# A change to a kernel

A Trainium2 kernel in raw Bass. Each change is traced through the code before it is run; then its result is given, and at the end why.

## The inputs

From the reference program:

~~~python
D_MODEL = 2048
BATCH = 1
SEQ = 256
DEPTH = 1
CHUNK = 64
N_MEM = 256
POOL_WINDOWS = (2, 4, 8, 16)
POOL_GROUPS = len(POOL_WINDOWS)
POOL_WIDTH = D_MODEL
POOL_GROUP_DIM = POOL_WIDTH // POOL_GROUPS
SSD_EXPAND = 2
SSD_INNER = SSD_EXPAND * D_MODEL
SSD_HEAD_DIM = 64
SSD_HEADS = SSD_INNER // SSD_HEAD_DIM
SSD_GROUPS = 8
SSD_STATE = 128
SSD_CONV = 4
SSD_CONV_DIM = SSD_INNER + 2 * SSD_GROUPS * SSD_STATE
N_BRANCH = 2
IN_COLS = POOL_WIDTH + SSD_INNER + SSD_CONV_DIM + SSD_HEADS + N_BRANCH * D_MODEL
X_HEADS = 4
X_HEAD_DIM = 128
X_WIDTH = X_HEADS * X_HEAD_DIM
D_FF = 5632
EPS = 1e-6
kernel_name = "hybrid_pool_ssd_macaron_sandwich_block"
~~~

The reference program's inputs, by name, type and shape:

~~~text
x: float32 [1, 256, 2048]
mem: float32 [1, 256, 2048]
ffn1_pre_g: float32 [1, 2048]
ffn1_w1: float32 [1, 2048, 5632]
ffn1_w3: float32 [1, 2048, 5632]
ffn1_w2: float32 [1, 5632, 2048]
ffn1_post_g: float32 [1, 2048]
mix_pre_g: float32 [1, 2048]
w_in: float32 [1, 2048, 16448]
b_gate: float32 [1, 4096]
pool_w: float32 [1, 4, 512, 512]
pool_scale: float32 [1, 2048]
w_pool_out: float32 [1, 2048, 2048]
conv_w: float32 [1, 4, 6144]
conv_b: float32 [1, 6144]
dt_bias: float32 [1, 64]
a_log: float32 [1, 64]
d_skip: float32 [1, 64]
ssd_norm_g: float32 [1, 4096]
w_ssd_out: float32 [1, 4096, 2048]
w_mix_out: float32 [1, 2048, 2048]
mix_post_g: float32 [1, 2048]
xattn_pre_g: float32 [1, 2048]
mem_norm_g: float32 [1, 2048]
w_q: float32 [1, 2048, 512]
w_k: float32 [1, 2048, 512]
w_v: float32 [1, 2048, 512]
w_xo: float32 [1, 512, 2048]
xattn_post_g: float32 [1, 2048]
ffn2_pre_g: float32 [1, 2048]
ffn2_w1: float32 [1, 2048, 5632]
ffn2_w3: float32 [1, 2048, 5632]
ffn2_w2: float32 [1, 5632, 2048]
ffn2_post_g: float32 [1, 2048]
~~~

## The kernel

This version passes the check below. Parts that the changes do not touch are left out, as marked.

~~~python
from contextlib import ExitStack
import concourse.bass as bass
from concourse import mybir
ALU = mybir.AluOpType
ACT = mybir.ActivationFunctionType
F32 = mybir.dt.float32
F32R = mybir.dt.float32r
BF16 = mybir.dt.bfloat16
AX = mybir.AxisListType
P = 128
RING = 4
AHEAD = 3
CK = 2
NCOL = 512
# ... lines 15 to 21 left out
def hybrid_block(nc, x, mem, ffn1_pre_g, ffn1_w1, ffn1_w3, ffn1_w2, ffn1_post_g, mix_pre_g, w_in, b_gate,
# ... lines 23 to 26 left out
    _, S, D = x.shape
# ... lines 28 to 33 left out
    T = S // P
    KD = D // P
    M = NCOL // P
    NJ = D // NCOL
    NP = DFF // NCOL
    CD = KD // CK
    CF = DFF // P // CK
# ... lines 41 to 47 stand in the diff
    def plan(name, chunks):
        start = jobs[names[-1]][1] + jobs[names[-1]][2] if names else 0
        jobs[name] = (len(names), start, chunks)
        names.append(name)
    def plan_ffn(f):
        for j in range(NP):
            plan(("gate", f, j), CD)
            plan(("up", f, j), CD)
# ... lines 56 to 113 left out
    def use(k, name):
        return areas[k].index(name) + 1
# ... lines 116 to 119 left out
    def pre_use(k, name):
        return [n for n in splits[k] if n[0][:3] == "pre"].index(name) + 1
    with ExitStack() as ctx:
        def at(name, kb, shape, dt=F32):
            return nc.alloc_sbuf_tensor_at(name, shape, dt, offset=BASE + int(kb * KB))
        raw = at("raw", 0, [P, RING, CK, NCOL])
        wh = at("wh", 16, [P, RING, CK, NCOL], F32R)
        wl = at("wl", 32, [P, RING, CK, NCOL], F32R)
        res = at("res", 48, [P, T, D])
        uh = at("uh", 64, [P, KD, S], F32R)
        ul = at("ul", 80, [P, KD, S], F32R)
# ... lines 131 to 143 stand in the diff
        F = at("F", 184, [P, T, D])
        mixh = at("mixh", 96, [P, KD, S], F32R)
        mixl = at("mixl", 112, [P, KD, S], F32R)
        poolh = at("poolh", 128, [P, M, S], F32R)
        pooll = at("pooll", 132, [P, M, S], F32R)
        pool_x = at("pool_x", 148, [P, M, S])
# ... lines 150 to 164 left out
        E = at("E", 140, [P, HPG, 2 * P])
# ... lines 166 to 200 left out
        V = at("V", 148, [P, T, NCOL])
# ... lines 202 to 230 left out
        J = ctx.enter_context(nc.psum_tensor("J", [P, 2, T, NCOL], F32))
        A = ctx.enter_context(nc.psum_tensor("A", [P, 2, T, NCOL], F32))
# ... lines 233 to 239 left out
        def sem(name):
            return ctx.enter_context(nc.semaphore(name))
# ... lines 242 to 245 left out
        used = sem("used")
# ... lines 247 to 250 left out
        t_moved = [sem("t_moved0"), sem("t_moved1")]
# ... lines 252 to 270 left out
        x_form_high = sem("x_form_high")
        x_form_low = sem("x_form_low")
        formed = sem("formed")
        form_high = sem("form_high")
        form_low = sem("form_low")
# ... lines 276 to 330 left out
        half_squares = sem("half_squares")
        v_moved = sem("v_moved")
        attended = sem("attended")
        o_high = sem("o_high")
        o_low = sem("o_low")
        stored = sem("stored")
# ... lines 337 to 349 stand in the diff
            return per * ((NP - 1) * f + o) + n
        def kept_count(f, blocks):
            return NP * f + 1 + blocks
        def column_two(f, which):
            return slot((which, f, 0)) == 1
# ... lines 355 to 390 left out
        def _(sp):
            chunk = [0]
            def load(src, i=None, per=0, view=None, top=False):
                c = chunk[0]
# ... lines 395 to 401 left out
                chunk[0] += 1
# ... lines 403 to 406 left out
            def load_x(k):
                xs = x[0].rearrange("(t p) d -> p t d", p=P)
                if k == 0:
                    c = slice(0, NCOL // 2)
                    sp.dma_start(res[:, :, c], xs[:, :, c]).then_inc(x_first, 16)
                elif k in (1, 2, 4, 5):
                    q = {1: 0, 2: 1, 4: 2, 5: 3}[k]
                    c = slice(q * NCOL + (NCOL // 2 if q == 0 else 0), (q + 1) * NCOL)
                    sp.dma_start(res[:, :, c], xs[:, :, c]).then_inc(x_loaded[q], 16)
            def ffn(f, w1, w3, w2, first_ahead=lambda k: None):
# ... lines 417 to 421 left out
                with sp.Fori(0, (NP - 1) // 2) as i:
                    for o in range(2):
                        chunk[0] = pair_chunk(f, o)
                        col = bass.ds(i * (2 * NCOL) + (1 + o) * NCOL, NCOL)
                        for which, k in pair_order(f):
                            load(panel((w1 if which == "gate" else w3)[0], k, col), i, 2 * PAIR, top=(k == 0))
                chunk[0] = first(("down", f, 0))
# ... lines 429 to 432 left out
                chunk[0] = end(("down", f, NJ - 1))
# ... lines 434 to 482 left out
        def _(pool):
# ... lines 484 to 522 left out
            pool.wait_ge(used, end(("down", 0, NJ - 1)))
# ... lines 524 to 531 left out
            pool.wait_ge(t_moved[1], use(1, "csT"))
# ... lines 533 to 566 left out
            pool.wait_ge(used, end(("ssd_out", NJ - 1)))
# ... lines 568 to 582 left out
        def _(pe):
            chunk = [0]
# ... lines 585 to 594 left out
            def token_chunks(name, xh, xl, ks, last_k, i=None, per=0, before=None, over=False, begin=lambda k, t: k == 0):
                o = tok(slot(name))
                for k in ks:
# ... lines 598 to 610 left out
                    for kk in range(CK):
                        for t in range(T):
                            a = xh[:, k * CK + kk, t * P:(t + 1) * P]
                            mm = nc.tensor.matmul(o[:, t], a, wl[:, r, kk], start=False,
                                                  stop=(over or k == last_k) and kk == CK - 1, skip_group_check=over)
                    mm.then_inc(used, 1)
            def last_by_half(name, xh, xl, n):
                o = tok(slot(name))
                held = [(k, take()) for k in range(n - HALVES[name], n)]
                for t in range(T):
                    for k, r in held:
                        for kk in range(CK):
# ... lines 623 to 625 left out
                            mm = nc.tensor.matmul(o[:, t], a, wl[:, r, kk], start=False, stop=(k == n - 1 and kk == CK - 1))
                        if t == T - 1:
                            mm.then_inc(used, 1)
                    if t == 0:
                        mm.then_inc(half_done, 1)
            def feature_chunks(name, xh, xl, ks, last_k, i=None, per=0, before=None):
                o = feat(slot(name))
                for k in ks:
# ... lines 634 to 636 left out
                    for kk in range(CK):
                        a, b = xh[:, k * CK + kk], xl[:, k * CK + kk]
                        for m in range(M):
# ... lines 640 to 643 left out
                            mm = nc.tensor.matmul(o[:, m], l, a, start=False,
                                                  stop=(k == last_k and kk == CK - 1), skip_group_check=True)
                    mm.then_inc(used, 1)
            def claim_area(k, name, i=None, per=1):
                n = use(k, name) - 1
                if n >= 1:
                    pe.wait_ge(t_moved[k], lin(n, i, per))
# ... lines 651 to 653 left out
            def pass_chunk(name, n, k, order, feature=False, after_first=lambda: None):
# ... lines 655 to 661 left out
                for p, which in enumerate(order):
                    if which == "low_x" and k % 2 == 0:
                        pe.wait_ge(half_low[a], pre_use(a, area_name))
                    elif which == "low_x":
                        pe.wait_ge(t_moved[a], use(a, area_name))
                    elif which == "low_w":
                        pe.wait_ge(low, c + 1)
                    xs = ul if which == "low_x" else uh
                    ws = wl if which == "low_w" else wh
                    for kk in range(CK):
                        begin = k == 0 and kk == 0 and p == 0
                        if feature:
                            for m in range(M):
                                mm = nc.tensor.matmul(feat(slot(name))[:, m], ws[:, r, kk, m * P:(m + 1) * P], xs[:, k * CK + kk],
                                                      start=(begin and m % 2 == 0), stop=False, skip_group_check=True)
                        else:
                            for t in range(T):
                                mm = nc.tensor.matmul(tok(slot(name))[:, t], xs[:, k * CK + kk, t * P:(t + 1) * P], ws[:, r, kk],
                                                      start=begin, stop=False)
                    if p == 0:
                        after_first()
                mm.then_inc(used, 1)
# ... lines 684 to 691 left out
            def turn_res(n, qs):
                for q in qs:
# ... lines 694 to 697 left out
                    claim_area(q % 2, (f"pre{n}", q))
                    turn(q % 2, res[:, :, q * NCOL:(q + 1) * NCOL])
            def turn_half(n, t, q):
                pe.wait_ge(res_ready, updated(n, t, q))
                if t == 0:
                    claim_area(q % 2, (f"pre{n}", q))
# ... lines 704 to 714 left out
            def after_halves(name, n, feature=False):
                idle = J[:, slot(name), 1, 0:P]
# ... lines 717 to 728 left out
            def pre_wait(n):
                def before(k):
                    if k % 2 == 0:
                        q = k // 2
                        pe.wait_ge(t_moved[q % 2], use(q % 2, (f"pre{n}", q)))
                return before
            def turn_rows():
                pe.wait_ge(rows_loaded, 16 * 9)
                widths = (P, 96, 96, 48)
                for n, wd in enumerate(widths):
                    tr = nc.tensor.transpose(J[:, 1, 0, sum(widths[:n]):sum(widths[:n + 1])], rows[0:wd, n, :], ident[0:wd, 0:wd])
                tr.then_inc(cols_ready, 1)
            def ffn(f):
                def turn_hidden():
                    pe.wait_ge(evacuated[slot(("up", f, 0))], moved(("up", f, NP - 1)))
                    claim_area(0, ("hidden", f, NP - 1))
                    turn(0, hid)
                def pair():
                    chunk[0] = first(("gate", f, 0))
                    claim(("gate", f, 0))
                    n = {0: 0, 1: 3}[f]
                    if f == 0:
                        pass_chunk(("gate", f, 0), n, 0, X_FIRST, after_first=lambda: turn_x_half(1))
                        turn_res(n, (1,))
                        pass_chunk(("gate", f, 0), n, 1, X_FIRST)
                        pass_chunk(("gate", f, 0), n, 2, X_FIRST)
                        turn_res(n, (2,))
                        pass_chunk(("gate", f, 0), n, 3, X_FIRST)
                        turn_res(n, (3,))
                        turn_rows()
                    else:
                        after_halves(("gate", f, 0), n)
                    token_chunks(("gate", f, 0), uh, ul, range(4, CD), CD - 1, before=pre_wait(n))
                    if f == 0:
                        pe.wait_ge(cols_ready, 4)
                    claim(("up", f, 0))
                    token_chunks(("up", f, 0), uh, ul, range(CD), CD - 1)
                def product(bank, sh, sl, th, tl, begin, end):
                    nc.tensor.matmul(bank, sl, th, start=begin, stop=False, skip_group_check=True)
                    nc.tensor.matmul(bank, sh, th, start=False, stop=False, skip_group_check=True)
                    return nc.tensor.matmul(bank, sh, tl, start=False, stop=end, skip_group_check=True)
# ... lines 770 to 775 stand in the diff
                    pe.wait_ge(high, lin(c + 1, i, per))
                    pe.wait_ge(low, lin(c + 1, i, per))
                    mm = product(A[:, 0, 0], uh[:, k, t0], ul[:, k, t0], wh[:, r1, 0], wl[:, r1, 0], begin, end)
                    if end:
                        mm.then_inc(products, 1)
# ... lines 781 to 787 stand in the diff
                        for which in ("gate", "up"):
                            s = slot((which, f, 0))
                            pe.wait_ge(evacuated[s], lin(moved((which, f, 0)) + o, i, 2))
                    product(J[:, 0, 0], uh[:, k + 1, t0], ul[:, k + 1, t0], wh[:, r1, 1], wl[:, r1, 1], begin, end).then_inc(used, 1)
# ... lines 792 to 798 stand in the diff
                            return k == SU and t == 1 and column_two(f, which)
                        token_chunks((which, f, 0), uh, ul, ks, CD - 1, i, 2 * PAIR, over=True, begin=begin)
# ... lines 801 to 821 stand in the diff
                chunk[0] = first(("down", f, 0))
                for j in range(NJ):
                    name = ("down", f, j)
                    claim(name)
                    before = split_wait if j == 0 else None
                    token_chunks(name, hidh, hidl, range(2), CF - 1, before=before)
# ... lines 828 to 830 left out
                    pe.wait_ge(t_moved[0], use(0, ("hidden", f, NP - 1)))
# ... lines 832 to 835 left out
                chunk[0] = end(("down", f, NJ - 1))
            pe.wait_ge(fill_ready, 1)
            fill(J[:, 1, 1, 0:P], ones, 7)
            pe.wait_ge(ident_loaded, 16)
            pe.wait_ge(first_row_loaded, 16)
            nc.tensor.transpose(J[:, 0, 0, 0:KD], rows[0:KD, 0, :], ident[0:KD, 0:KD]).then_inc(cols_ready, 1)
            turn_x_half(0)
            fill(J[:, 1, 1, 0:P], ident, 6)
# ... lines 844 to 854 left out
            o = J[0:HEADS, slot("dt"), 0, 0:S]
            wdh = wh[:, r].rearrange("p k n -> p (k n)").rearrange("p (k n) -> p k n", n=HEADS)
            wdl = wl[:, r].rearrange("p k n -> p (k n)").rearrange("p (k n) -> p k n", n=HEADS)
            for k in range(KD):
                nc.tensor.matmul(o, wdh[:, k], ul[:, k], start=(k == 0), stop=False)
                nc.tensor.matmul(o, wdh[:, k], uh[:, k], start=False, stop=False)
                mm = nc.tensor.matmul(o, wdl[:, k], uh[:, k], start=False, stop=(k == KD - 1))
            mm.then_inc(used, 1)
# ... lines 863 to 891 left out
            with pe.Fori(0, NJ) as j:
                chunk[0] = first(("gate_a", 0))
# ... lines 894 to 897 left out
            chunk[0] = first("C0")
            token_job("C0")
            def cb(half, pair):
                pe.wait_ge(bc_silu, 2 * half + 2)
                claim_area(1, ("cb", 2 * half + pair))
                for q in range(2):
                    m = 2 * pair + q
                    nc.tensor.matmul(A[:, 1, q, 0:S], bT[:, m, 0:P], cT[:, m, :], start=True, stop=True)
                    mm = nc.tensor.matmul(A[:, 1, q, S:S + P], bT[:, m, P:S], cT[:, m, P:S], start=True, stop=True)
                mm.then_inc(t_ready[1], 1)
# ... lines 908 to 914 left out
            def ssd(i=None):
                pe.wait_ge(w_ready, lin(GROUPS, i, 1) if i is None else i)
                pe.wait_ge(xdt_ready, lin(GROUPS, i, 1) if i is None else i)
                pe.wait_ge(t_moved[0], use(0, ("mid", GROUPS - 1)) - 1 if i is None else lin(use(0, ("mid", 0)) - 3, i, 2))
                nc.tensor.matmul(A[:, 0, 0], mid[:], Xrem[:], start=True, stop=True).then_inc(t_ready[0], 1)
                pe.wait_ge(t_moved[1], use(1, ("Y", GROUPS - 1)) - 1 if i is None else lin(use(1, ("Y", 0)) - 2, i, 1))
                for h in range(HPG):
                    c = slice(h * HEAD_DIM, (h + 1) * HEAD_DIM)
                    nc.tensor.matmul(A[:, 1, 0, c], E[:, h, 0:P], Xdt[:, 0, c], start=True, stop=True)
                    mm = nc.tensor.matmul(A[:, 1, 1, c], E[:, h, P:2 * P], Xdt[:, 1, c], start=True, stop=True)
                mm.then_inc(t_ready[1], 1)
            def turn_x(i=None):
                pe.wait_ge(xc_silu, GROUPS if i is None else i)
                n = use(0, ("xT", 0)) - 1
                pe.wait_ge(t_moved[0], n + 2 * (GROUPS - 1) if i is None else lin(n - 2, i, 2))
# ... lines 930 to 973 left out
            for j in range(NJ):
# ... lines 975 to 977 left out
                for k in range(CD):
                    if j == 0 and k == 3:
                        turn_merged(NJ - 1)
                    if j == 0 and k == CD - 2:
                        pe.wait_ge(t_moved[0], use(0, ("merged", NJ - 1)))
# ... lines 983 to 996 left out
            for t in range(T):
                claim_area(t, f"score{t}")
                for h in range(X_HEADS):
                    mm = nc.tensor.matmul(area(t)[:, h], qT[:, h, t * P:(t + 1) * P], kT[:, h], start=True, stop=True)
                mm.then_inc(t_ready[t], 1)
# ... lines 1002 to 1011 left out
            for mt in range(T):
                pe.wait_ge(t_moved[mt], use(mt, f"probT{mt}"))
            for mt in range(T):
                pe.wait_ge(v_moved, mt + 1)
                for h in range(X_HEADS):
                    mm = nc.tensor.matmul(feat(slot("attend"))[:, h], V[:, mt, h * P:(h + 1) * P], probT[:, mt, h],
                                          start=(mt == 0 and h % 2 == 0), stop=(mt == T - 1), skip_group_check=True)
                    if mt == T - 1 and h % 2 == 1:
                        mm.then_inc(attended, 1)
            for j in range(NJ):
# ... lines 1022 to 1025 left out
                if j == 0:
# ... lines 1027 to 1035 left out
                    for kk in range(CK):
                        for t in range(T):
                            mm = nc.tensor.matmul(o[:, t], ol[:, kk, t * P:(t + 1) * P], wh[:, r, kk], start=False, stop=False)
                    mm.then_inc(used, 1)
# ... lines 1040 to 1047 left out
        def _(act):
# ... lines 1049 to 1051 left out
            def split(c, i=None, per=0, kks=slice(0, CK)):
                r = c % RING
                act.wait_ge(loaded[r], lin(16 * (c // RING + 1), i, 16 * per // RING))
                if i is not None or c >= RING:
                    act.wait_ge(used, lin(c - RING + 1, i, per))
                nc.scalar.activation(wh[:, r, kks], raw[:, r, kks], ACT.Copy).then_inc(high, 1)
# ... lines 1058 to 1066 left out
            def done(i=None, per=0):
                act.wait_ge(used, lin(at_chunk[0], i, per))
            def first_split(r):
                act.wait_ge(loaded[r], 16)
                nc.scalar.activation(wh[:, r], raw[:, r], ACT.Copy).then_inc(high, 1)
# ... lines 1072 to 1087 left out
            def last_squares(name, factor):
# ... lines 1089 to 1093 left out
                for t in range(T):
                    if t == 0:
                        act.wait_ge(half_done, half(name))
                    else:
                        act.wait_ge(used, end(name))
# ... lines 1099 to 1107 left out
            def split_area(k, name, gain, dst):
                act.wait_ge(t_ready[k], use(k, name))
                area_high(k, gain, dst, range(M))
            def area_high(k, gain, dst, ms):
                for m in ms:
                    a = nc.scalar.activation(dst[:, m], area(k)[:, m], ACT.Copy, scale=cols[:, gain + m:gain + m + 1])
                    if m % 2 == 1:
                        a.then_inc(t_high[k], 1)
            def pre_high(n, q):
                split_area(q % 2, (f"pre{n}", q), G_COL[f"pre{n}"] + q * M, uh[:, q * M:(q + 1) * M])
# ... lines 1118 to 1151 left out
            def ffn(f):
                c0 = first(("gate", f, 0))
                gate, up = ("gate", f, 0), ("up", f, 0)
                def silu(gates):
                    for t in range(T):
                        a = nc.scalar.activation(hid[:, t], gates[:, t], ACT.Silu, scale=sr_u[:, t:t + 1])
                    a.then_inc(evacuated[slot(gate)], 1)
                def keep_hidden(i, o):
                    act.wait_ge(hid_loaded, lin(256 * pair_count(f, o, 1, 1), i, 512))
                    for t in range(T):
                        a = nc.scalar.activation(in_blocks(H[:, bass.ds(i * (2 * M) + o * M, M), t * P:(t + 1) * P]), hraw_blocks(t), ACT.Copy)
                    a.then_inc(hid_kept, 1)
                def last_high():
                    act.wait_ge(t_ready[0], use(0, ("hidden", f, NP - 1)))
                    nc.scalar.activation(hidh[:, (NP - 1) * M:NP * M], area(0), ACT.Copy).then_inc(t_high[0], 1)
                def down_split(n):
                    act.wait_ge(hid_kept, kept_count(f, n * CK // M + 1))
                    nc.scalar.activation(hidh[:, n * CK:(n + 1) * CK], H[:, n * CK:(n + 1) * CK], ACT.Copy).then_inc(down_high, 1)
                def pair():
                    to(c0 + CD)
                    act.wait_ge(normed, {0: 1, 1: 4}[f])
# ... lines 1173 to 1183 stand in the diff
                    split(c, i, per)
                    between()
                    form_split(u, 1, i, o)
                    split(c + 1, i, per, slice(1, CK))
                def formed_pair(i, o):
                    c, per = pair_chunk(f, o), 2 * PAIR
                    def last_silu():
                        act.wait_ge(used, lin(c - PAIR + GATE_END, i, per))
                        silu(tok(slot(gate)))
                    formed_unit(0, i, o, last_silu)
# ... lines 1194 to 1204 stand in the diff
                    for o in range(2):
                        formed_pair(i, o)
                d0 = first(("down", f, 0))
                at_chunk[0] = d0 - AHEAD
                advance()
                act.wait_ge(used, d0 - PAIR + GATE_END)
                silu(tok(slot(gate)))
# ... lines 1212 to 1225 left out
                for j in range(NJ - 1):
# ... lines 1227 to 1230 left out
                    else:
                        act.wait_ge(evacuated[slot(("up", f, 0))], moved(("up", f, NP - 1)))
# ... lines 1233 to 1240 left out
            def tokens_out(name, dst, i=None, per=0):
                n = f_number(name)
                act.wait_ge(used, lin(end(name), i, per))
                if n >= 1 or i is not None:
                    act.wait_ge(f_turned, lin(n, i, 1))
                for t in range(T):
                    a = nc.scalar.activation(dst[:, t], tok(slot(name))[:, t], ACT.Copy, scale=sr_u[:, t:t + 1])
# ... lines 1248 to 1262 left out
            act.wait_ge(t_moved[1], use(1, "dt"))
# ... lines 1264 to 1269 left out
            def pool_high(g):
                act.wait_ge(pooled_ready, g + 1)
                if g >= 1:
                    act.wait_ge(used, end(f"pw{g - 1}"))
                nc.scalar.activation(poolh[:], win_a[:], ACT.Copy).then_inc(pooled_high, 1)
            def pool_mixed(g):
                to(end(f"pw{g}"))
                done()
                for m in range(M):
                    c = PS_COL + g * M + m
                    a = nc.scalar.activation(mixh[:, g * M + m], feat(slot(f"pw{g}"))[:, m], ACT.Copy, scale=cols[:, c:c + 1])
# ... lines 1281 to 1334 left out
            def finish_z(g0, i=None):
                act.wait_ge(used, lin(end(("z", g0)), i, 2 * CD))
# ... lines 1337 to 1343 left out
            def x_copy(g0, i=None):
                act.wait_ge(t_ready[0], lin(use(0, ("xT", g0)), i, 2))
                nc.scalar.activation(X[:], A[:, 0], ACT.Copy).then_inc(t_moved[0], 1)
# ... lines 1347 to 1409 left out
            for j in range(NJ):
# ... lines 1411 to 1417 left out
                else:
                    to(nxt + 3)
                    act.wait_ge(t_ready[0], use(0, ("merged", j)))
                    nc.scalar.activation(uh[:, j * M:(j + 1) * M], area(0), ACT.Copy).then_inc(t_high[0], 1)
# ... lines 1422 to 1446 left out
            nc.scalar.activation(k_raw[:], tok(slot("k")), ACT.Copy).then_inc(evacuated[slot("k")], 1)
# ... lines 1448 to 1456 left out
            nc.scalar.activation(qT[:], feat(slot("q")), ACT.Copy).then_inc(evacuated[slot("q")], 1)
# ... lines 1458 to 1467 left out
            for mt in range(T):
                act.wait_ge(t_ready[mt], use(mt, f"probT{mt}"))
                nc.scalar.activation(probT[:, mt], area(mt), ACT.Copy).then_inc(t_moved[mt], 1)
            to(end("v"))
            act.wait_ge(half_done, half("v"))
            nc.scalar.activation(V[:, 0], tok(slot("v"))[:, 0], ACT.Copy).then_inc(v_moved, 1)
            done()
            nc.scalar.activation(V[:, 1], tok(slot("v"))[:, 1], ACT.Copy).then_inc(v_moved, 1)
            act.wait_ge(v_moved, T)
            act.sem_inc(evacuated[slot("v")], 1)
            for b in range(2):
                act.wait_ge(attended, b + 1)
                nc.scalar.activation(oh[:, 2 * b:2 * b + 2], feat(slot("attend"))[:, 2 * b:2 * b + 2], ACT.Copy).then_inc(o_high, 1)
# ... lines 1481 to 1493 left out
        def _(dve):
# ... lines 1495 to 1501 left out
            def split(c, i=None, per=0, kks=slice(0, CK)):
                r = c % RING
                dve.wait_ge(high, lin(c + 1, i, per))
                nc.vector.tensor_tensor(wl[:, r, kks], raw[:, r, kks], wh[:, r, kks].bitcast(F32), ALU.subtract).then_inc(low, 1)
# ... lines 1506 to 1514 left out
            def done(i=None, per=0):
                dve.wait_ge(used, lin(at_chunk[0], i, per))
            def first_split(r):
                dve.wait_ge(high, r + 1)
                nc.vector.tensor_tensor(wl[:, r], raw[:, r], wh[:, r].bitcast(F32), ALU.subtract).then_inc(low, 1)
# ... lines 1520 to 1615 left out
            def low_area(k, name, gain, hi, dst, ms):
                for m in ms:
                    if m % 2 == 0:
                        dve.wait_ge(t_high[k], high_use(k, name) - 1 + m // 2)
                    l = nc.vector.scalar_tensor_tensor(out=dst[:, m], in0=area(k)[:, m], scalar=cols[:, gain + m:gain + m + 1],
                                                       in1=hi[:, m].bitcast(F32), op0=ALU.mult, op1=ALU.subtract)
                    if m == 1:
                        l.then_inc(half_low[k], 1)
                    elif m == M - 1:
                        l.then_inc(t_moved[k], 1)
            def pre_low(n, q, ms=range(M)):
                low_area(q % 2, (f"pre{n}", q), G_COL[f"pre{n}"] + q * M, uh[:, q * M:(q + 1) * M], ul[:, q * M:(q + 1) * M], ms)
# ... lines 1628 to 1632 left out
            def pre_norm_behind(n, first_splits=lambda r: None):
# ... lines 1634 to 1646 left out
                if n == 0:
                    dve.wait_ge(cols_ready, 3)
                    nc.vector.tensor_copy(cols[:, KD:], J[:, 1, 0, KD:368]).then_inc(cols_ready, 1)
# ... lines 1650 to 1663 left out
                tr.then_inc(done, 1)
            def ffn(f):
                c0 = first(("gate", f, 0))
                gate, up = ("gate", f, 0), ("up", f, 0)
                def x_forms():
                    def step_of(ins, n):
# ... lines 1670 to 1676 stand in the diff
                    a11, a12 = xv[:, :, 0, 0:P], xv[:, :, 1, 0:P]
                    a21, a22 = xv[:, :, 0, P:S], xv[:, :, 1, P:S]
                    nc.vector.tensor_tensor(xf[:, :, 2], a11, a21, ALU.subtract)
# ... lines 1680 to 1688 stand in the diff
                                                           in1=hid[:, t], op0=ALU.mult, op1=ALU.mult)
                    h.then_inc(evacuated[slot(up)], 1)
                def last_low():
                    dve.wait_ge(t_high[0], high_use(0, ("hidden", f, NP - 1)))
                    sl = slice((NP - 1) * M, NP * M)
                    nc.vector.tensor_tensor(hidl[:, sl], area(0), hidh[:, sl].bitcast(F32), ALU.subtract).then_inc(t_moved[0], 1)
                def down_split(n):
                    dve.wait_ge(down_high, f * (NP - 1) * M // CK + n + 1)
                    sl = slice(n * CK, (n + 1) * CK)
                    nc.vector.tensor_tensor(hidl[:, sl], H[:, sl], hidh[:, sl].bitcast(F32), ALU.subtract).then_inc(down_low, 1)
                def weight_forms(u, i, o):
                    c, per = pair_chunk(f, o) + UNIT_AT[u], 2 * PAIR
                    r1, r2 = c % RING, (c + 1) % RING
                    for n, r in ((0, r1), (1, r2)):
                        dve.wait_ge(loaded[r], lin(16 * ((c + n) // RING + 1), i, 16 * per // RING))
                    def step_of(ins, n):
                        ins.then_inc(formed, 1)
                        dve.wait_ge(formed, lin(pair_count(f, o, 3 * SU, 3 * u + n), i, 6 * SU))
                    upper_rows = raw[:, r1:r2 + 1, 0] if r1 < r2 else raw[:, r1::r2 - r1, 0]
                    step_of(nc.vector.tensor_tensor(form[:, 0:2], raw[:, r2], upper_rows, ALU.subtract), 1)
                    step_of(nc.vector.tensor_tensor(form[:, 2], raw[:, r2, 1], form[:, 0], ALU.subtract), 2)
                    step_of(nc.vector.tensor_tensor(form[:, 3], raw[:, r1, 1], form[:, 2], ALU.subtract), 3)
# ... lines 1711 to 1724 stand in the diff
                    dve.wait_ge(seeded, lin(pair_count(f, o, 5, 2), i, 10))
                    nc.vector.tensor_tensor(form[:, 3], flat[:, 2], form[:, 1], ALU.add).then_inc(seeded, 1)
                def add_sums(which, n, i, o):
                    dve.wait_ge(seeded, lin(pair_count(f, o, 5, n - 1), i, 10))
                    s = slot((which, f, 0))
                    nc.vector.tensor_tensor(J[:, s], J[:, s], form[:, 2 * s:2 * s + 2], ALU.add).then_inc(seeded, 1)
                def formed_unit(u, i, o):
                    c, per = pair_chunk(f, o) + UNIT_AT[u], 2 * PAIR
                    weight_forms(u, i, o)
                    form_split(u, 0, i, o)
                    split(c, i, per)
                    form_split(u, 1, i, o)
                    split(c + 1, i, per, slice(1, CK))
# ... lines 1738 to 1744 stand in the diff
                    gate_product(tok(slot(up)))
                    split(c + 3, i, per)
# ... lines 1747 to 1766 stand in the diff
                to(c0 + 2 * CD - AHEAD)
                with dve.Fori(0, (NP - 1) // 2) as i:
                    for o in range(2):
                        formed_pair(i, o)
                d0 = first(("down", f, 0))
                at_chunk[0] = d0 - AHEAD
# ... lines 1773 to 1780 left out
                dve.wait_ge(evacuated[slot(gate)], moved(("gate", f, NP - 1)))
                gate_product(tok(slot(up)))
# ... lines 1783 to 1794 left out
            nc.vector.tensor_copy(cols[:, 0:KD], J[:, 0, 0, 0:KD]).then_inc(cols_ready, 1)
# ... lines 1796 to 1800 left out
            def pool_window(g):
# ... lines 1802 to 1816 left out
                nc.vector.tensor_tensor(win_a[:], win_b[:], pool_x[:], ALU.subtract).then_inc(pooled_ready, 1)
            def pool_low(g):
                dve.wait_ge(pooled_high, g + 1)
                nc.vector.tensor_tensor(pooll[:], win_a[:], poolh[:].bitcast(F32), ALU.subtract).then_inc(pooled_low, 1)
            def pool_mixed(g):
                to(end(f"pw{g}"))
                dve.wait_ge(pw_high, g + 1)
                for m in range(M):
                    c = PS_COL + g * M + m
                    l = nc.vector.scalar_tensor_tensor(out=mixl[:, g * M + m], in0=feat(slot(f"pw{g}"))[:, m],
                                                       scalar=cols[:, c:c + 1], in1=mixh[:, g * M + m].bitcast(F32),
                                                       op0=ALU.mult, op1=ALU.subtract)
# ... lines 1829 to 1858 left out
            dve.wait_ge(t_ready[0], use(0, "rbc"))
            nc.vector.tensor_copy(rbc[:], A[:, 0, 0, 0:S]).then_inc(t_moved[0], 1)
            to(end("pin0"))
            turn_tokens("pin0", f_raw)
            dve.wait_ge(t_moved[0], use(0, "rbc"))
# ... lines 1864 to 1866 left out
            nc.vector.tensor_tensor(dt_rows[:], J[0:HEADS, slot("dt"), 0, 0:S], rbc[0:HEADS], ALU.mult).then_inc(evacuated[slot("dt")], 1)
            to(end("dt") + 2)
            dve.wait_ge(mix_loaded, 64)
            dve.wait_ge(t_ready[1], use(1, "dt"))
            dtr, ab, ex, lg = (dtw[:, n:n + T] for n in (DTR, AB, EX, LG))
            dtv, av = (small[:, n:n + T] for n in (DTV, AV))
            nc.vector.tensor_tensor(dtr, A[:, 1, 0, 0:T * HEADS].rearrange("p (t h) -> p t h", t=T),
                                    dtb_bc[:].unsqueeze(1).to_broadcast([P, T, HEADS]), ALU.add).then_inc(t_moved[1], 1)
# ... lines 1875 to 1894 left out
            dve.wait_ge(t_ready[1], use(1, "cs"))
            link(nc.vector.tensor_copy(small[:, REM], A[:, 1, 1, 0:HEADS]))
            nc.vector.tensor_copy(small[:, CS:CS + T], A[:, 1, 0, 0:T * HEADS].rearrange("p (t h) -> p t h", t=T)).then_inc(t_moved[1], 1)
            for g in range(3):
                to(end(f"pin{g + 1}"))
                turn_tokens(f"pin{g + 1}", f_raw)
                if g == 0:
                    dve.wait_ge(t_ready[1], use(1, "csT"))
                    nc.vector.tensor_copy(cst[:], A[:, 1, 0, 0:P]).then_inc(t_moved[1], 1)
# ... lines 1904 to 1941 left out
            def cb_masked(half, pair):
                dve.wait_ge(t_ready[1], use(1, ("cb", 2 * half + pair)))
# ... lines 1944 to 1948 left out
                l.then_inc(t_moved[1], 1)
# ... lines 1950 to 1953 left out
            dve.wait_ge(t_moved[1], use(1, ("cb", 1)))
# ... lines 1955 to 1961 left out
            def finish_gate(g0, i=None):
                dve.wait_ge(t_ready[1], lin(use(1, ("Y", g0)), i, 1))
                nc.vector.tensor_tensor(yb[:], A[:, 1], yb[:], ALU.add).then_inc(t_moved[1], 1)
                dve.wait_ge(t_ready[0], lin(use(0, ("mid", g0)), i, 2))
                h_sl = slice(g0 * HPG, (g0 + 1) * HPG) if i is None else bass.ds(i * HPG + g0 * HPG, HPG)
                nc.vector.tensor_tensor(by_head(carried[:]), by_head(A[:, 0, 0]),
                                        small[:, AV + 1, h_sl].unsqueeze(2).to_broadcast([P, HPG, HEAD_DIM]),
                                        ALU.mult).then_inc(t_moved[0], 1)
                dve.wait_ge(t_moved[1], lin(use(1, ("Y", g0)), i, 1))
                dve.wait_ge(t_moved[0], lin(use(0, ("mid", g0)), i, 2))
# ... lines 1972 to 1993 left out
            def scale_x(g0, i=None):
                dve.wait_ge(t_moved[0], lin(use(0, ("xT", g0)), i, 2))
# ... lines 1996 to 2002 left out
            def group(i=None):
# ... lines 2004 to 2008 left out
                def subtract(hs):
# ... lines 2010 to 2034 left out
                subtract(range(HPG // 2, HPG)).then_inc(seg_ready, 1)
# ... lines 2036 to 2102 left out
            def merged_low(j):
                dve.wait_ge(t_high[0], high_use(0, ("merged", j)))
                nc.vector.tensor_tensor(ul[:, j * M:(j + 1) * M], area(0), uh[:, j * M:(j + 1) * M].bitcast(F32),
                                        ALU.subtract).then_inc(t_moved[0], 1)
# ... lines 2107 to 2167 left out
            for t in range(T):
                n = slice(t * X_HEADS, (t + 1) * X_HEADS)
                dve.wait_ge(t_ready[t], use(t, f"score{t}"))
                link(nc.vector.tensor_reduce(smax[:, 0, n], area(t), AX.X, ALU.max))
                nc.vector.tensor_scalar(smax[:, 1, n], smax[:, 0, n], sr_q[:, t:t + 1], -1.0, ALU.mult, ALU.mult).then_inc(max_ready, 1)
            for t in range(T):
# ... lines 2174 to 2177 left out
                dve.sem_inc(t_moved[t], 1)
# ... lines 2179 to 2222 left out
~~~

## The check

Each version is built for the chip and then run in the instruction-level simulator with its race detector on. The run must end, and the outputs must be finite and agree with the reference within bounds. A version can fail by a data race, a semaphore race, a deadlock, NaN or inf, wrong values, a read of memory that it has not written, or a refusal by the build. The simulator fills memory that was never written with NaN and refuses most reads of bytes that still belong to an earlier tile.

## Change 1, to the kernel above

~~~diff
--- before.py
+++ after.py
@@ -41,7 +41,7 @@
     CI = INNER // P // CK
     CX = NCOL // P // CK
     WG = HPG * HEAD_DIM
-    SU = 2
+    SU = 3
     assert T == 2 and WG == NCOL and HPG == 8 and NP % 2 == 1 and (2 * CF) % RING == 0
     jobs = {}
     names = []
@@ -131,13 +131,13 @@
         hidh = at("hidh", 96, [P, DFF // P, S], F32R)
         hidl = at("hidl", 140, [P, DFF // P, S], F32R)
         H = at("H", 140, [P, DFF // P, S])
-        form_h = at("form_h", 96, [P, 4, NCOL], F32R)
-        form_l = at("form_l", 104, [P, 4, NCOL], F32R)
+        form_hs = [at(f"form_h{n}", 96 + 8 * n, [P, 4, NCOL], F32R) for n in range(2)]
+        form_ls = [at(f"form_l{n}", 112 + 8 * n, [P, 4, NCOL], F32R) for n in range(2)]
         form = at("form", 128, [P, 4, NCOL])
-        xf_h = at("xf_h", 136, [P, SU, 4, P], F32R)
-        xf_l = at("xf_l", 188, [P, SU, 4, P], F32R)
+        xf_hs = [at(f"xf_h{u}", (136, 138, 188)[u], [P, 4, P], F32R) for u in range(SU)]
+        xf_ls = [at(f"xf_l{u}", (180, 182, 190)[u], [P, 4, P], F32R) for u in range(SU)]
         xv = at("xv", 128, [P, SU, CK, S])
-        xf = at("xf", 132, [P, SU, 4, P])
+        xf = at("xf", 112, [P, SU, 4, P])
         hid = at("hid", 184, [P, T, NCOL])
         turned = at("turned", 192, [P, M, M, T, 32])
         hraw = at("hraw", 196, [P, M, S])
@@ -337,13 +337,13 @@
         def lin(static, i, per):
             return static if i is None else i * per + static
         PAIR = 2 * CD
-        UNIT_AT = (0, 7)
+        UNIT_AT = (0, 5, 9)
         def pair_order(f):
             columns = sorted(("gate", "up"), key=lambda w: slot((w, f, 0)))
-            return ([(w, 0) for w in columns] + [("gate", k) for k in (2, 3, 4, 5, 6)] + [(w, 1) for w in columns]
-                    + [("up", k) for k in (2, 3, 4)] + [("gate", 7)] + [("up", k) for k in (5, 6, 7)])
-        UP_HELD = 12
-        GATE_END = 13
+            return ([(w, 0) for w in columns] + [("gate", k) for k in (3, 4, 5)] + [(w, 1) for w in columns]
+                    + [("gate", 6), ("up", 3)] + [(w, 2) for w in columns] + [("up", 4), ("up", 5), ("gate", 7), ("up", 6), ("up", 7)])
+        UP_HELD = 13
+        GATE_END = 14
         def pair_chunk(f, o):
             return first(("gate", f, 0)) + PAIR * (1 + o)
         def pair_count(f, o, per, n):
@@ -770,6 +770,7 @@
                 def seven_products(u, i, o):
                     c, per = pair_chunk(f, o) + UNIT_AT[u], 2 * PAIR
                     r1, r2, k = c % RING, (c + 1) % RING, CK * u
+                    form_h, form_l = form_hs[u % 2], form_ls[u % 2]
                     t0, t1 = slice(0, P), slice(P, S)
                     begin, end = u == 0, u == SU - 1
                     three = [(A[:, 1, 1], 1, 2), (A[:, 0, 1], 2, 1), (A[:, 1, 0], 0, 0)]
@@ -781,7 +782,7 @@
                     pe.wait_ge(form_high, lin(pair_count(f, o, 2 * SU, 2 * u + 2), i, 4 * SU))
                     pe.wait_ge(form_low, lin(pair_count(f, o, 2 * SU, 2 * u + 2), i, 4 * SU))
                     for bank, xs, ws in three:
-                        mm = product(bank, xf_h[:, u, xs], xf_l[:, u, xs], form_h[:, ws], form_l[:, ws], begin, end)
+                        mm = product(bank, xf_hs[u][:, xs], xf_ls[u][:, xs], form_h[:, ws], form_l[:, ws], begin, end)
                         if end:
                             mm.then_inc(products, 1)
                     if u == 0:
@@ -792,7 +793,7 @@
                     product(J[:, 0, 1], uh[:, k + 1, t1], ul[:, k + 1, t1], form_h[:, 3], form_l[:, 3], begin, end)
                     pe.wait_ge(high, lin(c + 2, i, per))
                     pe.wait_ge(low, lin(c + 2, i, per))
-                    product(J[:, 1, 0], xf_h[:, u, 3], xf_l[:, u, 3], wh[:, r2, 1], wl[:, r2, 1], begin, end).then_inc(used, 1)
+                    product(J[:, 1, 0], xf_hs[u][:, 3], xf_ls[u][:, 3], wh[:, r2, 1], wl[:, r2, 1], begin, end).then_inc(used, 1)
                 def formed_pair(i, o):
                     def plain(which, ks):
                         def begin(k, t):
@@ -801,21 +802,25 @@
                     c = pair_chunk(f, o)
                     seven_products(0, i, o)
                     chunk[0] = c + 2
-                    plain("gate", range(2, 7))
+                    plain("gate", range(3, 6))
                     seven_products(1, i, o)
                     chunk[0] = c + UNIT_AT[1] + 2
-                    plain("up", range(2, 5))
+                    plain("gate", range(6, 7))
+                    plain("up", range(3, 4))
+                    seven_products(2, i, o)
+                    chunk[0] = c + UNIT_AT[2] + 2
+                    plain("up", range(4, 6))
                     pe.wait_ge(seeded, lin(pair_count(f, o, 5, 4), i, 10))
                     plain("gate", range(7, 8))
                     pe.wait_ge(seeded, lin(pair_count(f, o, 5, 5), i, 10))
-                    plain("up", range(5, 8))
+                    plain("up", range(6, 8))
                 def split_wait(k):
                     if k < (NP - 1) * M // CK:
                         pe.wait_ge(down_high, f * (NP - 1) * M // CK + k + 1)
                         pe.wait_ge(down_low, f * (NP - 1) * M // CK + k + 1)
                 pair()
-                pe.wait_ge(x_form_high, f + 1)
-                pe.wait_ge(x_form_low, f + 1)
+                pe.wait_ge(x_form_high, SU * (f + 1))
+                pe.wait_ge(x_form_low, SU * (f + 1))
                 with pe.Fori(0, (NP - 1) // 2) as i:
                     for o in range(2):
                         formed_pair(i, o)
@@ -1173,11 +1178,12 @@
                     act.sem_inc(hid_kept, 1)
                     to(c0 + CD + 3)
                     act.wait_ge(x_formed, 4 * (f + 1))
-                    nc.scalar.activation(xf_h[:], xf[:], ACT.Copy).then_inc(x_form_high, 1)
+                    for u in range(SU):
+                        nc.scalar.activation(xf_hs[u][:], xf[:, u], ACT.Copy).then_inc(x_form_high, 1)
                     to(c0 + 2 * CD - AHEAD)
                 def form_split(u, h, i, o):
                     act.wait_ge(formed, lin(pair_count(f, o, 3 * SU, 3 * u + (1, 3)[h]), i, 6 * SU))
-                    nc.scalar.activation(form_h[:, 2 * h:2 * h + 2], form[:, 2 * h:2 * h + 2], ACT.Copy).then_inc(form_high, 1)
+                    nc.scalar.activation(form_hs[u % 2][:, 2 * h:2 * h + 2], form[:, 2 * h:2 * h + 2], ACT.Copy).then_inc(form_high, 1)
                 def formed_unit(u, i, o, between=lambda: None):
                     c, per = pair_chunk(f, o) + UNIT_AT[u], 2 * PAIR
                     form_split(u, 0, i, o)
@@ -1194,11 +1200,14 @@
                     for n in range(2, UNIT_AT[1]):
                         split(c + n, i, per)
                     formed_unit(1, i, o)
+                    for n in range(UNIT_AT[1] + 2, UNIT_AT[2]):
+                        split(c + n, i, per)
+                    formed_unit(2, i, o)
                     act.wait_ge(form_low, lin(pair_count(f, o, 2 * SU, 2 * SU), i, 4 * SU))
                     act.wait_ge(products, lin(pair_count(f, o, 4, 1), i, 8))
                     nc.scalar.activation(form[:, 0], A[:, 0, 0], ACT.Copy).then_inc(product_kept, 1)
                     keep_hidden(i, o)
-                    for n in range(UNIT_AT[1] + 2, PAIR):
+                    for n in range(UNIT_AT[2] + 2, PAIR):
                         split(c + n, i, per)
                 pair()
                 with act.Fori(0, (NP - 1) // 2) as i:
@@ -1670,7 +1679,8 @@
                         ins.then_inc(x_formed, 1)
                         dve.wait_ge(x_formed, 4 * f + n)
                     n = {0: 0, 1: 3}[f]
-                    dve.wait_ge(t_moved[0], use(0, (f"pre{n}", 0)))
+                    for a in range(T):
+                        dve.wait_ge(t_moved[a], use(a, (f"pre{n}", a)))
                     k = CK * SU
                     both = [x[:, 0:k].bitcast(F32).rearrange("p (u k) s -> p u k s", u=SU) for x in (uh, ul)]
                     step_of(nc.vector.tensor_tensor(xv[:], both[0], both[1], ALU.add), 1)
@@ -1680,9 +1690,10 @@
                     step_of(nc.vector.tensor_tensor(xf[:, :, 0], a21, a22, ALU.add), 2)
                     step_of(nc.vector.tensor_tensor(xf[:, :, 1], xf[:, :, 0], a11, ALU.subtract), 3)
                     step_of(nc.vector.tensor_tensor(xf[:, :, 3], a12, xf[:, :, 1], ALU.subtract), 4)
-                    dve.wait_ge(x_form_high, f + 1)
-                    nc.vector.tensor_tensor(xf_l[:], xf[:], xf_h[:].bitcast(F32), ALU.subtract).then_inc(x_form_low, 1)
-                    dve.wait_ge(x_form_low, f + 1)
+                    dve.wait_ge(x_form_high, SU * (f + 1))
+                    for u in range(SU):
+                        nc.vector.tensor_tensor(xf_ls[u][:], xf[:, u], xf_hs[u][:].bitcast(F32), ALU.subtract).then_inc(x_form_low, 1)
+                    dve.wait_ge(x_form_low, SU * (f + 1))
                 def gate_product(ups):
                     for t in range(T):
                         h = nc.vector.scalar_tensor_tensor(out=hid[:, t], in0=ups[:, t], scalar=sr_u[:, t:t + 1],
@@ -1711,14 +1722,14 @@
                 def form_split(u, h, i, o):
                     dve.wait_ge(form_high, lin(pair_count(f, o, 2 * SU, 2 * u + h + 1), i, 4 * SU))
                     sl = slice(2 * h, 2 * h + 2)
-                    nc.vector.tensor_tensor(form_l[:, sl], form[:, sl], form_h[:, sl].bitcast(F32), ALU.subtract).then_inc(form_low, 1)
+                    nc.vector.tensor_tensor(form_ls[u % 2][:, sl], form[:, sl], form_hs[u % 2][:, sl].bitcast(F32), ALU.subtract).then_inc(form_low, 1)
                 def sums(i, o):
                     flat = A[:].rearrange("p s t n -> p (s t) n")
                     dve.wait_ge(products, lin(pair_count(f, o, 4, 2), i, 8))
                     dve.wait_ge(product_kept, lin(pair_count(f, o, 1, 1), i, 2))
                     dve.wait_ge(form_low, lin(pair_count(f, o, 2 * SU, 2 * SU), i, 4 * SU))
                     nc.vector.tensor_tensor(form[:, 3], flat[:, 3], form[:, 0], ALU.add).then_inc(seeded, 1)
-                    split(pair_chunk(f, o) + UNIT_AT[1] + 3, i, 2 * PAIR)
+                    split(pair_chunk(f, o) + UNIT_AT[2] + 3, i, 2 * PAIR)
                     dve.wait_ge(products, lin(pair_count(f, o, 4, 4), i, 8))
                     dve.wait_ge(seeded, lin(pair_count(f, o, 5, 1), i, 10))
                     nc.vector.tensor_tensor(form[:, 1:3], flat[:, 1:3], form[:, 3].unsqueeze(1).to_broadcast([P, 2, NCOL]), ALU.add).then_inc(seeded, 1)
@@ -1738,7 +1749,7 @@
                     split(c + 2, i, per)
                 def formed_pair(i, o):
                     c, per = pair_chunk(f, o), 2 * PAIR
-                    b = UNIT_AT[1]
+                    b = UNIT_AT[2]
                     formed_unit(0, i, o)
                     dve.wait_ge(used, lin(c, i, per))
                     dve.wait_ge(evacuated[slot(gate)], lin(moved(gate) + o, i, 2))
@@ -1747,20 +1758,22 @@
                     dve.wait_ge(evacuated[slot(up)], lin(moved(up) + o, i, 2))
                     dve.wait_ge(hid_kept, lin(kept_count(f, o), i, 2))
                     turn_blocks(turned, hid, turned_ready)
-                    for n in range(4, b):
+                    for n in range(4, UNIT_AT[1]):
                         split(c + n, i, per)
                     dve.wait_ge(form_low, lin(pair_count(f, o, 2 * SU, 2), i, 4 * SU))
                     formed_unit(1, i, o)
+                    for n in range(UNIT_AT[1] + 3, b):
+                        split(c + n, i, per)
+                    dve.wait_ge(form_low, lin(pair_count(f, o, 2 * SU, 4), i, 4 * SU))
+                    formed_unit(2, i, o)
                     sums(i, o)
                     split(c + b + 4, i, per)
                     dve.wait_ge(used, lin(c + b + 2, i, per))
                     add_sums("gate", 4, i, o)
                     split(c + b + 5, i, per)
-                    split(c + b + 6, i, per)
-                    split(c + b + 7, i, per)
                     dve.wait_ge(used, lin(c + UP_HELD, i, per))
                     add_sums("up", 5, i, o)
-                    split(c + b + 8, i, per)
+                    split(c + b + 6, i, per)
                     dve.wait_ge(seeded, lin(pair_count(f, o, 5, 5), i, 10))
                 to(c0 + CD + 1)
                 x_forms()
~~~

### Trace

1. The hunks, in order.
 - `SU` goes from 2 to 3.
 - SBUF: `form_h`/`form_l` become pairs at 96/104 and 112/120 KB. `xf_hs` sit at 136/138/188, `xf_ls` at 180/182/190, and `xf` moves from 132 to 112.
 - Schedule: `UNIT_AT` becomes (0, 5, 9), with a new `pair_order`, `UP_HELD` 13 and `GATE_END` 14.
 - TensorE: `seven_products` picks buffers by `u % 2`, a third unit is added, the plain chunks are regrouped, and `x_form_high`/`x_form_low` waits become `SU * (f + 1)`.
 - ScalarE: three `xf_hs` copies, `form_split` by parity, a third unit.
 - VectorE: `x_forms` waits for both areas and makes three lows; `form_split`, `sums` and `formed_pair` are regrouped.

2. Chunk order. `pair_order` gives 0,1 = k 0; 2,3,4 = gate 3,4,5; 5,6 = k 1; 7 = gate 6; 8 = up 3; 9,10 = k 2; 11,12 = up 4,5; 13 = gate 7; 14,15 = up 6,7. That is 16 = PAIR. TensorE's groups follow it: `chunk[0] = c + 2`, then c+7, then c+11. Both matrices cover k 0 to 7 once. Gate ends after 14 chunks, and the chunks before gate 7 number 13. Both constants agree.

3. Split order. ScalarE: 0,1; 2..4; 5,6; 7,8; 9,10; 11..15. VectorE: 0,1,2 in the unit (the context line `split(c + 2, i, per)` ends it), 3, 4, then 5,6,7, then `range(8, 9)`, then 9,10,11, then 12 inside `sums`, 13, 14, 15. Each chunk is split once, in ascending order, so the counts in `high` and `low` mean what the waits assume.

4. Do the SBUF bytes collide? A `form_hs` entry is 4*512*4 = 8 KiB: 96–104, 104–112; lows 112–120, 120–128; `form` 128–136. Each `xf` part is 4*128*4 = 2 KiB: 136–140 for two highs, 188–192 for the third high and low. `hid` is 184–188 and `turned` starts at 192. `xv` is 3*2*256*4 = 6 KiB, 128–134; `xf` is 112–118. During the forms these are disjoint.

5. Does `H` (140–184) hit `xf_ls[0]` and `xf_ls[1]` at 180–184? `keep_hidden` writes blocks `i * (2 * M) + o * M`, i at most 4: the last is 36..39, ending at exactly 180. Blocks 40..43 are written only by `last_low`, through `hidl`. It waits on `t_high[0]`, which follows the `hidden` turn that TensorE does after the loop. TensorE's matmuls complete in program order by the Trainium skill's TensorE page, so its reads of `xf_ls` are over.

6. `form_ls[0]` overwrites `xf` at 112. VectorE has waited for `x_form_high, SU * (f + 1)` (ScalarE's three reads) and `x_form_low, SU * (f + 1)` (its own). `form` overwrites `xv`, whose readers are VectorE steps that `x_formed` waits close. Ordered.

7. `x_forms` now reads `uh`/`ul` blocks 0..5; blocks 4 and 5 come from pre q=1 in area 1. `dve.wait_ge(t_moved[a], use(a, (f"pre{n}", a)))` for a = 1 names exactly that. `"p (u k) s"` with u = 3 splits 6 blocks as 3 by 2; the operands [P,3,128] match.

8. Unit 2 rewrites `form_hs[0]`, read by TensorE for unit 0. What orders ScalarE behind it? ScalarE has run `split(c + 8)`, whose wait is `used >= c+5`; unit 0's last product raises `used` to c+2. VectorE writes `form_ls[0]` after `form_high`, which follows that wait. For the next pair's unit 0, ScalarE's split of chunk 15 waited for c+12, and unit 2 ended at c+11. For unit 1 the gap is a whole pair. All three reuses are ordered by semaphores.

9. `form` is single. Before unit 1 VectorE waits `form_low` 2, before unit 2 `form_low` 4, so the ScalarE reads behind each low are done. ScalarE writes `form[:, 0]` after `form_low` 6 and product 1.

10. PSUM. The banks of A and three of J start at u = 0 and A ends at u = 2, so `products` still rises by 4 per pair. The fourth J bank, `J[:, 1, 1]`, starts at `k == SU`, t = 1: k = 3 is the first plain chunk of both matrices. `add_sums("gate")` waits used c+11, when unit 2 and gate 6 are finished; TensorE meanwhile writes only up banks (chunks 11, 12). `add_sums("up")` waits c+13, when up 5 is done; TensorE then writes gate 7, and up 6 waits `seeded` 5. Gate 7 waits `seeded` 4. No bank is shared.

11. Could the waits lock? Unit 2: ScalarE stops on product 1, which needs chunk 9 split, already done by both engines. `keep_hidden` needs `turned_ready`, sent before unit 1. VectorE's split 11 then gets `high`. In `sums`, split 12 needs ScalarE's wait used c+9, met after up 3. Product 4 needs only unit 2's forms. Split 14 needs used c+11, met with chunk 10. The wait c+13 needs lows 11 and 12, both done. Split 15 needs used c+12. The chain moves.

12. Earlier part: split 8 by ScalarE needs used c+5, which needs lows up to chunk 4, all before unit 1. `last_silu` waits c-2, gate 7 of the previous pair, whose `seeded` 4 came earlier. No cycle. The SP loads' own waits stand in left-out lines; raw slots were read by weight forms before the `low` or `used` that could free them.

13. Slot wrap: c is a multiple of 4 for f = 0, so r1 = 0, 1, 1 with r2 = r1+1. A wrap (3, 0), should f = 1 have one, would be covered by the other arm of `upper_rows`.

14. Down phase: `down_split` writes `hidh` over 96–128. The printed ScalarE wait `d0 - PAIR + GATE_END` is 14 chunks, past unit 2's 11. `form` stayed at 128. Tenants of 112–118 and 180–192 in left-out lines cannot be seen; by `x_formed` the pre-norm is done, and the block's row transposes were waited on through `cols_ready` 3.

15. Accuracy: six of sixteen feature blocks, up from four, go through the seven-product form with high/low splits; the error grows only mildly.

16. Forecast: a pass. The riskiest new access is unit 2's write of `form_hs[0]`, closed by ScalarE's `act.wait_ge(used, lin(c - RING + 1, i, per))` in the split of chunk 8. What doubt remains is in unseen tenants of 112–118 and 180–192 KB and in the numeric bound.

Verdict before the run: it passes the check (chance of passing: 82 in 100).

### Result

The version passed the check. It also gave the right result on a Trainium2 chip.

## Why change 1 passed

A near version failed with a data race:

~~~text
RaceCondition: Single-core race (core 0)
WRITE(form_h_58) without proper synchronization with prior op READ(form_h_58) which is PE instruction #307, but this WRITE is only synchronized with PE instructions through #299.
Prior Instruction I-3467 :  PE Matmult out=[dt.float32@A_set+512:[[2048, 128], [1, 512]]] in=[dt.float32r@form_h_58_set+512:[[2048, 128], [1, 512]], dt.float32r@xf_h_61_set+768:[[1536, 128], [1, 128]]] start_tensor_calc=False stop_tensor_calc=False tile_size=(128, 128) tile_position=(0, 0) 
[cut]
~~~

From that version to this one (the hunks that bear on the fault; 4 others are left out):

~~~diff
--- before.py
+++ after.py
@@ -132,11 +132,11 @@
         hidl = at("hidl", 140, [P, DFF // P, S], F32R)
         H = at("H", 140, [P, DFF // P, S])
-        form_h = at("form_h", 96, [P, 4, NCOL], F32R)
-        form_l = at("form_l", 104, [P, 4, NCOL], F32R)
+        form_hs = [at(f"form_h{n}", 96 + 8 * n, [P, 4, NCOL], F32R) for n in range(2)]
+        form_ls = [at(f"form_l{n}", 112 + 8 * n, [P, 4, NCOL], F32R) for n in range(2)]
         form = at("form", 128, [P, 4, NCOL])
-        xf_h = at("xf_h", 112, [P, SU, 4, P], F32R)
-        xf_l = at("xf_l", 118, [P, SU, 4, P], F32R)
+        xf_hs = [at(f"xf_h{u}", (136, 138, 188)[u], [P, 4, P], F32R) for u in range(SU)]
+        xf_ls = [at(f"xf_l{u}", (180, 182, 190)[u], [P, 4, P], F32R) for u in range(SU)]
         xv = at("xv", 128, [P, SU, CK, S])
-        xf = at("xf", 134, [P, SU, 4, P])
+        xf = at("xf", 112, [P, SU, 4, P])
         hid = at("hid", 184, [P, T, NCOL])
         turned = at("turned", 192, [P, M, M, T, 32])
@@ -771,4 +771,5 @@
                     c, per = pair_chunk(f, o) + UNIT_AT[u], 2 * PAIR
                     r1, r2, k = c % RING, (c + 1) % RING, CK * u
+                    form_h, form_l = form_hs[u % 2], form_ls[u % 2]
                     t0, t1 = slice(0, P), slice(P, S)
                     begin, end = u == 0, u == SU - 1
@@ -1178,9 +1179,10 @@
                     to(c0 + CD + 3)
                     act.wait_ge(x_formed, 4 * (f + 1))
-                    nc.scalar.activation(xf_h[:], xf[:], ACT.Copy).then_inc(x_form_high, 1)
+                    for u in range(SU):
+                        nc.scalar.activation(xf_hs[u][:], xf[:, u], ACT.Copy).then_inc(x_form_high, 1)
                     to(c0 + 2 * CD - AHEAD)
                 def form_split(u, h, i, o):
                     act.wait_ge(formed, lin(pair_count(f, o, 3 * SU, 3 * u + (1, 3)[h]), i, 6 * SU))
-                    nc.scalar.activation(form_h[:, 2 * h:2 * h + 2], form[:, 2 * h:2 * h + 2], ACT.Copy).then_inc(form_high, 1)
+                    nc.scalar.activation(form_hs[u % 2][:, 2 * h:2 * h + 2], form[:, 2 * h:2 * h + 2], ACT.Copy).then_inc(form_high, 1)
                 def formed_unit(u, i, o, between=lambda: None):
                     c, per = pair_chunk(f, o) + UNIT_AT[u], 2 * PAIR
@@ -1720,5 +1723,5 @@
                     dve.wait_ge(form_high, lin(pair_count(f, o, 2 * SU, 2 * u + h + 1), i, 4 * SU))
                     sl = slice(2 * h, 2 * h + 2)
-                    nc.vector.tensor_tensor(form_l[:, sl], form[:, sl], form_h[:, sl].bitcast(F32), ALU.subtract).then_inc(form_low, 1)
+                    nc.vector.tensor_tensor(form_ls[u % 2][:, sl], form[:, sl], form_hs[u % 2][:, sl].bitcast(F32), ALU.subtract).then_inc(form_low, 1)
                 def sums(i, o):
                     flat = A[:].rearrange("p s t n -> p (s t) n")
~~~

The place most easily broken is the reuse of `form_hs`: ScalarE writes it for a new unit while TensorE may still read it for an earlier one. Before its forms for unit 2, ScalarE has run `split(c + 8)`, and `act.wait_ge(used, lin(c - RING + 1, i, per))` gives `used` c+5.

Unit 1 begins at c+5; its first increment makes c+6 and its last c+7. So that wait does not cover unit 1, but it covers unit 0, which ends at c+2.

`form_hs[u % 2]` lets unit 2 overwrite only unit 0's buffer. The next pair's unit 0 follows the split of chunk 15, which waits for c+12, while unit 2 ends at c+11.

The near version had one `form_h`. Its message names a read of `form_h` at +512 with `xf_h` at +768 into A+512, which is unit 1's product (u = 1, xs = 2, ws = 1). In the printed code only ScalarE's `form_split` writes `form_h`, and its next write after unit 1's is unit 2's, ordered only through PE #299, short of #307.

In the kernel before change 1 one buffer sufficed: unit 1 stood at chunk 7, after a split of chunk 6 that waits for c+3, past unit 0's c+2. The rule comes from the code and the message: a rewrite by another engine needs a wait that covers the last read.

The trace in hindsight. The forecast was right. Step 8 decided it, with the right counts: c+5 against unit 0's c+2, and c+12 against c+11.

Step 14 is false in "`down_split` writes `hidh` over 96–128": 20 splits of 2 blocks at 1 KiB each cover 96–136, so `form` at 128–136 is overwritten too, and `last_high` takes 136–140, the place of `xf_hs[0]` and `xf_hs[1]`. `last_high` waits for the `hidden` turn after the loop, as step 5 argued for the lows.

The SP loads in step 12, the chain from `turned_ready` to `hid_loaded` in step 11, f = 1's slots in step 13 and the tenants in step 14 rested on left-out lines. The run settles the doubts over tenants and the numeric bound.

To carry over. When an unrolled schedule gains units that share a scratch buffer, compute for each rewrite the counter value its engine has already waited for, and compare it with the value at which the buffer's last reader finishes; alternating two buffers moves that reader one unit back.
